# A change to a kernel

A Trainium2 kernel in raw Bass. Each change is traced through the code before it is run; then its result is given, and at the end why.

## The inputs

From the reference program:

~~~python
D_MODEL = 1024
BATCH = 1
SEQ = 128
DEPTH = 2
DEC_BATCH = 1
DEC_SEQ = 256
PAST_LEN = 128
F32 = jnp.float32
NEG = -1e30
GRID_W = 64
HEAD_DIM = 64
SCALE = HEAD_DIM ** -0.5
ROPE_BASE = 10000.0
EPS = 1e-6
HG_HEADS = 4
HG_DK = 64
HG_DV = 64
HG_W = HG_HEADS * HG_DK
HG_CHUNK = 16
WIN_HEADS = 6
WIN_KV = 2
WIN = 128
POOL_GROUPS = 4
POOL_GC = 64
POOL_W = POOL_GROUPS * POOL_GC
POOL_SIZES = (2, 4, 8, 16)
NA_HEADS = 4
NA_KH = 8
NA_KW = 16
NA_QW = 16
NA_SPAN = NA_QW + NA_KW
QBLK = 128
N_BRANCH = 4
BRANCH_W = (HG_W, WIN_HEADS * HEAD_DIM, POOL_W, NA_HEADS * HEAD_DIM)
MIX_W = sum(BRANCH_W)
IN_SIZES = (HG_W, HG_W, HG_W, HG_W, HG_W,
            WIN_HEADS * HEAD_DIM, WIN_KV * HEAD_DIM, WIN_KV * HEAD_DIM,
            POOL_W,
            NA_HEADS * HEAD_DIM, NA_HEADS * HEAD_DIM, NA_HEADS * HEAD_DIM)
IN_COLS = sum(IN_SIZES)
N_EXPERTS = 32
TOP_K = 4
D_EXPERT = 256
D_SHARED = 256
ROUTED_SCALE = 2.5
MOE_BLK = 128
~~~

The reference program's inputs, by name, type and shape:

~~~text
x_prompt: float32 [1, 128, 1024]
x_sample: float32 [1, 256, 1024]
cache_win_k: float32 [1, 2, 128, 2, 64]
cache_win_v: float32 [1, 2, 128, 2, 64]
cache_na_k: float32 [1, 2, 128, 4, 64]
cache_na_v: float32 [1, 2, 128, 4, 64]
state_hgrn: float32 [1, 2, 2, 4, 64, 64]
c: float32 [1, 1024]
c_ctx: float32 [1024]
w_mod: float32 [2, 1024, 6144]
b_mod: float32 [2, 6144]
norm1_g: float32 [2, 1024]
norm2_g: float32 [2, 1024]
w_in: float32 [2, 1024, 2944]
w_mgate: float32 [2, 1024, 4096]
b_mgate: float32 [2, 4096]
hg_lb: float32 [2, 2, 256]
hg_onorm: float32 [2, 64]
win_qn: float32 [2, 64]
win_kn: float32 [2, 64]
win_sink: float32 [2, 6]
pool_w: float32 [2, 4, 64, 64]
pool_scale: float32 [2, 256]
na_qn: float32 [2, 64]
na_kn: float32 [2, 64]
na_rpb: float32 [2, 4, 15, 31]
w_branch: float32 [2, 1152, 1024]
w_out: float32 [2, 1024, 1024]
w_router: float32 [2, 1024, 32]
b_router: float32 [2, 32]
w_eg: float32 [2, 32, 1024, 256]
w_eu: float32 [2, 32, 1024, 256]
w_ed: float32 [2, 32, 256, 1024]
w_sg: float32 [2, 1024, 256]
w_su: float32 [2, 1024, 256]
w_sd: float32 [2, 256, 1024]
~~~

## The kernel

This version passes the check below. Parts that the changes do not touch are left out, as marked.

~~~python
import concourse.bass as bass
from concourse import mybir
from contextlib import ExitStack
import itertools
F32 = mybir.dt.float32
ALU = mybir.AluOpType
ACT = mybir.ActivationFunctionType
AX = mybir.AxisListType
P = 128
D = 1024
KC = D // P
T = 384
NT = T // P
# ... lines 14 to 28 left out
DSLOT = 2 * D
# ... lines 30 to 33 left out
NBANK = 4
# ... lines 35 to 46 left out
for _n, _w in (("eps", 1), ("ones", 128), ("fold", NE),
               ("ident", 128), ("mask0", 128), ("mask1", 128), ("chunk", TC),
# ... lines 49 to 53 left out
CNA = CN["ident"][0]
class Cursor:
    def __init__(self, order):
        self.order, self.at = order, 0
    def next(self):
        i = self.order[self.at]
        self.at = (self.at + 1) % len(self.order)
        return i
    def restart(self, order=None):
        self.at = 0
        if order is not None:
            self.order = order
FULL = 8
EXTRA = 18
PAIR_KINDS = "fhhfh" * 3 + "fhhh"
def expert_plan():
    jobs, unit_of = [], [0] * NE
    full, half = 0, FULL
    for q, kind in enumerate(PAIR_KINDS):
        if kind == "f":
            jobs.append((full, (2 * q, 2 * q + 1)))
            unit_of[full] = 2 * q
            full += 1
# ... lines 77 to 81 left out
    assert full == FULL - 1 and half == NE
# ... lines 83 to 91 left out
LOOP_JOB = sum(units[0] < 2 * LOOP_PAIR for _, units in JOBS)
# ... lines 93 to 114 left out
START_MODS = [(0, b) for b in (2, 3, 0, 1)]
ATT_MODS = [[(0, b) for b in range(4, 11)], [(1, b) for b in range(6, 10)]]
GAP_MODS = [[(0, 11), (1, 2), (1, 3)], [(1, 10), (1, 11)]]
TAIL_MODS = [(1, 0), (1, 1)]
NORM_MODS = [(1, 4), (1, 5)]
def attention_fill(l):
    plan = (("6m7", "8m9", "amb", "cmd", "mem", "mf"),
            ("6m7", "89", "ab", "cd", "mem", "mf"))[l]
# ... lines 123 to 131 left out
def slot_plan():
    free, slots, jobs = list(range(NSLOT)), [], []
    for l in range(DEPTH):
# ... lines 135 to 140 left out
        def passing(n):
            for _ in range(n):
                take("once")
                give("once")
        passing(6 + (len(START_MODS) if l == 0 else len(TAIL_MODS) + len(NORM_MODS)))
# ... lines 146 to 174 left out
GROUPS = [(b, tr, c0, n, t) for b, groups in enumerate(PROJ) for tr, c0, n in groups
# ... lines 176 to 182 left out
def build(nc, A, O):
    ctx = ExitStack()
    with ctx:
        def sb(name, shape):
            return ctx.enter_context(nc.sbuf_tensor(name, shape, F32))
        def sem(name):
            return ctx.enter_context(nc.semaphore(name))
# ... lines 190 to 212 left out
        mod_pair = [mod_rows[:, :], uT_flat[:, 0:512]]
# ... lines 214 to 230 left out
        def ib(name, shape, dt):
            return ctx.enter_context(nc.sbuf_tensor(name, shape, dt))
# ... lines 233 to 236 left out
        key, at_extra, nextra, incl = (moe(NE, of=1) for _ in range(4))
# ... lines 238 to 240 left out
        unit_k, row_k, gate_k = (moe(NT * TOPK, of=1) for _ in range(3))
# ... lines 242 to 248 left out
        h2_d = nc.dram_tensor("h2_rows", [T, D], F32, kind="Internal").ap()
        sum_d = [nc.dram_tensor(f"expert_sums{b}", [2 * T, D // 2], F32, kind="Internal").ap() for b in range(2)]
# ... lines 251 to 266 left out
        QE, KE, QX, L, C, DD = (ar(2, T) for _ in range(6))
# ... lines 268 to 301 left out
        hN = ar(NT, D)
        XG = [ar(D), ar(D)] + [hN[:, t, :] for t in range(NT)]
        XT = [ar(KC, P), ar(KC, P)]
        Y = [ar(D // 2), ar(D // 2)]
# ... lines 306 to 315 left out
        XL = merged_flat[:, 4 * T:4 * T + D]
        row_hot = arena[:, used[0] - DSLOT - D:used[0] - DSLOT][:, 0:NT * TOPK * HB].rearrange("p (a b) -> p a b", b=HB)
# ... lines 318 to 323 left out
        acc = acc_flat.rearrange("p (t n) -> p t n", n=D)
        acc_second = merged_flat.rearrange("p (t n) -> p t n", n=D)
# ... lines 326 to 329 left out
        Ysh = acc_flat.rearrange("p (t n) -> p t n", n=D // 2)
        vb = [ctx.enter_context(nc.psum_tensor(f"vb{i}", [P, 512], F32)) for i in range(NBANK)]
        ab = [ctx.enter_context(nc.psum_tensor(f"ab{i}", [P, 512], F32)) for i in range(NBANK)]
# ... lines 333 to 336 left out
        ident = c_("ident")
        vfull = [sem(f"vfull{i}") for i in range(NBANK)]
        vfree = [sem(f"vfree{i}") for i in range(NBANK)]
        afull = [sem(f"afull{i}") for i in range(NBANK)]
        afree = [sem(f"afree{i}") for i in range(NBANK)]
# ... lines 342 to 345 left out
        mod_rows_ready = sem("mod_rows_ready")
# ... lines 347 to 427 left out
        acc_added = sem("both_sums_added")
# ... lines 429 to 454 left out
        def _(sp):
            cur = Cursor(SLOTS[0])
            def load(parts, s=None):
                s = cur.next() if s is None else s
                sp.wait_ge(freed[s], 1).then_inc(freed[s], -1)
                for dst, src in parts(slots[s]):
                    sp.dma_start(dst, src).then_inc(loaded[s], 32 // len(parts(slots[s])))
            def sums_back():
                sp.wait_ge(routed_done[0], 1).then_inc(routed_done[0], -1)
                for t in range(NT):
                    sp.dma_start(acc[:, t, :].rearrange("p (k n) -> p k n", k=2), acc_now[0][t]).then_inc(acc_in[t], 16)
            for l in range(DEPTH):
                cur.restart(SLOTS[l])
                def layer(name, l=l):
                    return A[name][bass.ds(l, 1)].rearrange("l a b -> (l a) b")
                def columns(name, b, w=512, l=l):
                    load(lambda s: [(s[:, 0:KC * w].rearrange("p (c n) -> p c n", c=KC),
                                     layer(name, l).rearrange("(p c) n -> p c n", c=KC)[:, :, 512 * b:512 * b + w])])
                def mods(which):
                    for lm, b in which:
                        columns("w_mod", b, l=lm)
# ... lines 476 to 484 stand in the diff
                    two, nb = PASSES[p], u // 4
                    if u % 8 == 0:
                        def rows(s):
                            at, parts = 0, []
                            for b in two:
                                y0, n = BRANCH_CHUNKS[b][0], len(BRANCH_CHUNKS[b])
                                parts.append((s[:, 512 * at:512 * (at + n)].rearrange("p (c n) -> p c n", c=n),
                                              layer("w_branch")[P * y0:P * (y0 + n), :].rearrange(
                                                  "(c p) n -> p c n", c=n)[:, :, 256 * nb:256 * nb + 512]))
                                at += n
                            return parts
                        load(rows)
                    load(lambda s: [(s[:, 2048 * k:2048 * (k + 1)].rearrange("p (c n) -> p c n", c=KC),
                                     layer("w_mgate").rearrange("(p c) n -> p c n", c=KC)[
                                         :, :, D * b + 256 * nb:D * b + 256 * nb + 256])
                                    for k, b in enumerate(two)])
                for u in range(0, EARLY_UNITS, 4):
                    branch_and_gate(0, u)
# ... lines 503 to 511 left out
                for kind, x in itertools.chain(*attention_fill(l)):
                    if kind == "mod":
                        mods([ATT_MODS[l][x]])
# ... lines 515 to 521 left out
                mods(GAP_MODS[l])
# ... lines 523 to 537 left out
                for x, (r, _) in enumerate(JOBS):
# ... lines 539 to 552 left out
        def _(pool):
# ... lines 554 to 644 left out
        def _(pe):
            v, a, sl = Cursor(range(NBANK)), Cursor(range(NBANK)), Cursor(SLOTS[0])
            release = []
            def mm(out, lhsT, rhs, start, stop, last=False):
                i = nc.tensor.matmul(out, lhsT, rhs, start=start, stop=stop, skip_group_check=True)
                if release and not last:
                    i.then_inc(release.pop(0), 1)
                return i
            def group(ring, body):
                b = ring.next()
                banks, full, free = (vb, vfull, vfree) if ring is v else (ab, afull, afree)
                pe.wait_ge(free[b], 1).then_inc(free[b], -1)
                last = body(banks[b])
                last.then_inc(full[b], 1)
            def slot():
                s = sl.next()
# ... lines 661 to 667 left out
            def run(out, pairs, chunks=False):
                for k, (x, y) in enumerate(pairs):
                    if chunks:
                        pe.wait_ge(h_ready, 1).then_inc(h_ready, -1)
                    last = mm(out, x, y, k == 0, k == len(pairs) - 1, k == len(pairs) - 1)
                return last
            def trans(bank, blocks):
                for k, x in enumerate(blocks):
                    last = nc.tensor.transpose(bank[:, P * k:P * k + P], x, ident)
                return last
            def mean_square():
                def squares(o):
                    for c in range(KC):
                        pe.wait_ge(sq_ready, 1).then_inc(sq_ready, -1)
                        last = mm(o[:, 0:T], c_("ones"), sq[:, c, :], c == 0, c == KC - 1, c == KC - 1)
# ... lines 683 to 686 left out
            def up(b, x, w):
                pe.wait_ge(vfree[b], 1).then_inc(vfree[b], -1)
                wu = w[:, :].rearrange("p (c k n) -> p c k n", c=KC, k=2)
                for c in range(KC):
                    for k in range(2):
                        last = mm(vb[b][HB * k:HB * k + HB, 0:2 * P], x(c), wu[:, c, k, :], c == 0, c == KC - 1, c == KC - 1)
# ... lines 693 to 696 left out
            def down(b, w, full=vfull[2:]):
                pe.wait_ge(at_ready, 1).then_inc(at_ready, -1)
                pe.wait_ge(vfree[2 + b], 1).then_inc(vfree[2 + b], -1)
                for i in range(2):
                    for k in range(2):
                        last = mm(vb[2 + b][HB * k:HB * k + HB, :], aT[b][:, HB * i:HB * i + HB],
                                  w[:, D * i + 512 * k:D * i + 512 * k + 512], i == 0, i == 1, i == 1)
                last.then_inc(full[b], 1)
            def turned(b, g):
                x = XL if b is None else XG[b]
# ... lines 707 to 712 left out
            for l in range(DEPTH):
                v.restart(), a.restart()
                def mod_block():
                    s, w = slot()
                    def block(o):
                        for c in range(KC):
                            q = 32 * (c % 4)
                            last = mm(o[q:q + 32, :], scT[:, c, :], wview(w)[:, c, :], c < 4, c >= 4, c == KC - 1)
                        return last
                    group(a, block)
                    release.append(freed[s])
                def mod_turned(rows=mod_rows):
                    pe.wait_ge(mod_rows_ready, 1).then_inc(mod_rows_ready, -1)
                    def fold(o):
                        for n in range(4):
                            last = mm(o[:, 2 * n:2 * n + 2], rows[:, P * n:P * n + P], c_("fold")[:, 0:2], True, True, True)
                        return last
                    group(v, fold)
                block_slot = {}
                def project(i):
                    b, tr, c0, n, t = GROUPS[i]
                    if b not in block_slot:
                        block_slot[b] = slot()
                    s, w = block_slot[b]
                    width = min(512, 2944 - 512 * b)
                    wv = w[:, 0:KC * width].rearrange("p (c n) -> p c n", c=KC)
                    o0 = c0 - 512 * b
                    if tr:
                        group(a, lambda o: run(o[:, 0:T], [(wv[:, c, o0:o0 + n], hT[:, c, :]) for c in range(KC)],
                                               chunks=i == 0))
                    else:
                        group(v if c0 == 768 else a,
                              lambda o: run(o[:, 0:n], [(hT[:, c, P * t:P * t + P], wv[:, c, o0:o0 + n])
# ... lines 746 to 759 stand in the diff
                    project(i)
                pe.wait_ge(vproj_done, 1).then_inc(vproj_done, -1)
                for r in range(2):
                    late = EARLY + LATE * r
                    for i in range(4):
                        project(late + i)
                    pe.wait_ge(rec_ready, 1).then_inc(rec_ready, -1)
                    for t in range(NT):
                        group(v, lambda o: trans(o, [L[:, pr, P * t:P * t + P] for pr in range(2)]))
                    project(late + 4)
                    pe.wait_ge(kdn_ready, 1).then_inc(kdn_ready, -1)
                    for t in ((0, 1, 2), (0, 2, 1))[r]:
                        pe.wait_ge(vx_ready, 1).then_inc(vx_ready, -1)
                        for pr in range(2):
                            def ds(o):
                                for h2 in range(2):
                                    h = 2 * pr + h2
                                    last = mm(o[64 * h2:64 * h2 + 64, :], kdN[:, t, 64 * h:64 * h + 64], VX[:, h, :],
# ... lines 778 to 782 left out
                    def pair_of_banks():
                        banks = [v.next(), v.next()]
# ... lines 785 to 787 left out
                    for t in range(NT):
                        banks = pair_of_banks()
                        for pr in range(2):
                            for h2 in range(2):
                                last = mm(vb[banks[h2]][:, P * pr:P * pr + P], KE[64 * h2:64 * h2 + 64, pr, P * t:P * t + P],
                                          QE[64 * h2:64 * h2 + 64, pr, P * t:P * t + P], True, True, True)
                                if pr == 1:
                                    last.then_inc(vfull[banks[h2]], 1)
                    for t in range(NT):
                        pe.wait_ge(att_ready, 1).then_inc(att_ready, -1)
                        banks = pair_of_banks()
                        for pr in range(2):
                            for h2 in range(2):
                                h = 2 * pr + h2
                                mm(vb[banks[h2]][:, P * pr:P * pr + P].rearrange("p (a b) -> p a b", b=HD), attS[t][:, h, :],
                                   nat[:, t, HD * h:HD * h + HD].unsqueeze(1).to_broadcast([P, 2, HD]), pr == 0, False)
                        for pr in range(2):
                            for g in range(4):
                                row = TC * t + 2 * g + (t > 0) + r
                                for h2 in range(2):
                                    q = slice(64 * h2, 64 * h2 + 64)
                                    last = mm(vb[banks[h2]][32 * g:32 * g + 32, P * pr:P * pr + P],
                                              QX[q, pr, P * t + 32 * g:P * t + 32 * g + 32],
                                              S[q, pr, row:row + 2, :].rearrange("p a b -> p (a b)"), False, True, True)
                                    if pr == 1 and g == 3:
                                        last.then_inc(vfull[banks[h2]], 1)
                pe.wait_ge(pooled_ready, 1).then_inc(pooled_ready, -1)
                for k in range(2):
                    def pmap(o):
                        for h2 in range(2):
                            q = slice(64 * h2, 64 * h2 + 64)
                            mm(o[q, 0:P], poolw[q, k, :], uT[q, k, 8:8 + P], True, True)
                            last = mm(o[q, P:T], poolw[q, k, :], uT[q, k, 152:152 + 256], True, True)
# ... lines 821 to 833 left out
                def branch_of(two, u):
# ... lines 835 to 839 left out
                    group(v, lambda o: run(o[:, 0:T], [(wbv[:, at + j, col:col + P], yT[:, y, :])
                                                       for j, y in enumerate(ys)]))
# ... lines 842 to 865 left out
                def scores(j):
                    at = [head_place(i)[:4] for i in PAIRS[j]]
                    for t in range(NT):
                        banks = [v.next(), v.next()]
                        for b in banks:
                            pe.wait_ge(vfree[b], 1).then_inc(vfree[b], -1)
                        for part in range(1 if t == 0 else 2):
                            for b, (qc, kc, cc, p0) in zip(banks, at):
# ... lines 874 to 876 left out
                                last = mm(vb[b][:, n0:n1], qkT[q, qc, P * t:P * t + P], keys, True, True, True)
                                if part == (t > 0):
                                    last.then_inc(vfull[b], 1)
# ... lines 880 to 882 left out
                def fill(step, open_mod):
                    for kind, x in step:
                        if kind == "unit":
                            gated(PASSES[0], x)
                        if open_mod:
                            mod_turned()
                        open_mod = kind == "mod"
                        if open_mod:
                            mod_block()
# ... lines 892 to 895 left out
                for j, pair in enumerate(PAIRS):
# ... lines 897 to 904 left out
                    def pv(o):
                        at = [head_place(i)[4:] for i in pair]
                        for m, (vcol, _, _, op) in enumerate(at):
                            mm(o[op:op + 64, 0:P], nat[:, 0, vcol:vcol + 64], pT[m][:, 0, :], True, True)
                        for t in (1, 2):
                            for k in range(3):
                                for m, (vcol, ccol, _, op) in enumerate(at):
                                    values = (nat[:, 1, vcol:vcol + 64], nat[:, 2, vcol:vcol + 64], vc[:, ccol:ccol + 64])[k]
                                    last = mm(o[op:op + 64, P * t:P * t + P], values, pT[m][:, 1 + 3 * (t - 1) + k, :],
# ... lines 914 to 925 left out
                for c in range(KC):
                    group(v, lambda o: run(o[:, 0:T], [(wview(wo[k // 4][1], 4)[:, k % 4, c:D:KC], merged[:, k, :])
# ... lines 928 to 930 left out
                for _ in range(2):
                    mod_block()
                mod_turned(mod_pair[0])
                for _ in GAP_MODS[l][2:]:
                    mod_block()
                mod_turned(mod_pair[1])
                def router(o):
                    for c in range(KC):
                        pe.wait_ge(h_ready, 1).then_inc(h_ready, -1)
                        q = NE * (c % 4)
                        last = mm(o[q:q + NE, 0:T], wr[:, c, :], hT[:, c, :], c < 4, c >= 4, c == KC - 1)
# ... lines 942 to 944 left out
                def scores_by_token(o):
                    for t in range(NT):
                        last = mm(o[:, NE * t:NE * t + NE], logits[:, P * t:P * t + P], c_("fold"), True, True, True)
                    return last
                group(a, scores_by_token)
                for _ in GAP_MODS[l][2:]:
                    mod_turned(mod_pair[0])
# ... lines 952 to 958 left out
                o = vb[3]
# ... lines 960 to 963 left out
                run(o[0:NE, P:P + 2], [(chosen[:, u, :], c_("ones")[:, 0:2]) for u in range(NT)]).then_inc(vfull[3], 1)
# ... lines 965 to 967 left out
                mm(vb[2][:, 0:NE], c_("token")[0:NE, 0:1].to_broadcast([NE, P]), at_rank, True, True, True).then_inc(vfull[2], 1)
# ... lines 969 to 971 left out
                mm(vb[1][:, 0:2 * NE], c_("ones")[0:NE, :], rank_rows, True, True, True).then_inc(vfull[1], 1)
# ... lines 973 to 978 left out
                def unit_tables(o):
                    n = NT * TOPK
                    for x in range(n):
                        for at, w in ((0, unit_token), (NUX, unit_weight)):
                            for k in range(2):
                                last = mm(o[HB * k:HB * k + HB, at:at + NUX], row_hot[:, x, :], w[:, x, :],
                                          x == 0 and at == 0, x == n - 1 and at > 0, x == n - 1 and at > 0)
                    return last
                for n in range(SHARED):
                    if n == TABLE_AFTER:
                        pe.wait_ge(entries_ready, 1).then_inc(entries_ready, -1)
                        b = a.next()
                        pe.wait_ge(afree[b], 1).then_inc(afree[b], -1)
                        unit_tables(ab[b]).then_inc(tables_full, 1)
# ... lines 993 to 995 left out
                    else:
                        down((n - 1) % 2, wd_, shared_full if n <= SHARED // 2 else vfull[2:])
# ... lines 998 to 1038 left out
                        flush()
                before = None
                for x, (_, units) in enumerate(JOBS):
                    if x == LOOP_JOB:
                        unit_down(*before)
                        before = None
                        flush()
                        late_jobs()
                    for u in units:
                        ends = u == units[0], u == units[-1]
                        unit_up(u, job_slot(l, x), *ends)
                        if before and u < NSTAT - 1:
                            unit_down(*before)
                        if u // 2 + 1 < NPAIR:
                            if u % 2 == 0:
                                rows_gathered(u // 2 + 1)
                            turned((u // 2 + 1) % DEEP, u % 2)
                        hidden(u % 2)
                        before = (u, job_down(x)) + ends
# ... lines 1058 to 1064 stand in the diff
                    for b in range(2):
                        pe.wait_ge(dloaded[w[b]], 16).then_inc(dloaded[w[b]], -16)
                    for k in range(2):
                        pe.wait_ge(vfree[2 + k], 1).then_inc(vfree[2 + k], -1)
                        for i in range(2):
                            for b in range(2):
                                last = mm(vb[2 + k][HB * b:HB * b + HB, :], aT[b][:, HB * i:HB * i + HB],
                                          dslots[w[b]][:, D * i + 512 * k:D * i + 512 * k + 512], i == 0, i == 1, i == 1)
                        last.then_inc(vfull[2 + k], 1)
                    release.extend([dfreed[w[0]], dfreed[w[1]]])
                last_pair_down()
                if l == 0:
                    mod_block()
# ... lines 1078 to 1098 stand in the diff
            f = nc.scalar.activation
            def empty(body):
                b = a.next()
                act.wait_ge(afull[b], 1).then_inc(afull[b], -1)
                body(ab[b]).then_inc(afree[b], 1)
            def tell(s):
                act.drain().then_inc(s, 1)
            def warm(fn):
                act.drain()
                f(warmed, c_("eps"), fn)
            for b in range(NBANK):
                act.sem_inc(afree[b], 1)
            act.dma_start(cT[:, :, :], A["cT"]).then_inc(c_loaded, 16)
            act.dma_start(xT[:, :, :], A["xT"]).then_inc(start_in, 16)
            act.dma_start(con[:, 0:CNA], A["con"][:, 0:CNA]).then_inc(start_in, 16)
            act.dma_start(bm[:, :, :].rearrange("p a b -> p (a b)"), A["bm"]).then_inc(params_in, 16)
            act.wait_ge(c_loaded, 16).then_inc(c_loaded, -16)
            act.wait_ge(scT_cleared, 1)
            f(scT[:, :, 0:2], cT[:, :, :], ACT.Silu)
            tell(silu_c_ready)
            for l in range(DEPTH):
# ... lines 1120 to 1125 left out
                        act.dma_start(dst, A[name][bass.ds(l, 1)].rearrange("l p n -> (l p) n"))\
                            .then_inc(late_params_in, 16)
                    act.dma_start(wr[:, :, :], A["w_router"][bass.ds(l, 1)].rearrange("l (p c) n -> (l p) c n", c=KC))\
                        .then_inc(late_params_in, 16)
                if l > 0:
                    late_params()
                def squares():
                    for c in range(KC):
                        act.wait_ge(x_ready, 1).then_inc(x_ready, -1)
                        f(sq[:, c, :], xT[:, c, :], ACT.Square).then_inc(sq_ready, 1)
                def root():
                    empty(lambda o: f(rstd[:, :], o[:, 0:T], ACT.Sqrt, bias=c_("eps"), scale=1.0 / D))
                    tell(root_ready)
                def shift(k):
                    for c in range(KC):
                        act.wait_ge(h_scaled, 1).then_inc(h_scaled, -1)
                        f(hT[:, c, 0:P], hT[:, c, 0:P], ACT.Identity, bias=mT[:, l, 3 * k, c, 0:1])
                        f(hT[:, c, P:T], hT[:, c, P:T], ACT.Identity, bias=mT[:, l, 3 * k, c, 1:2]).then_inc(h_ready, 1)
                def mod_row(rows=mod_rows[:, :]):
# ... lines 1145 to 1150 stand in the diff
                    f(lbw[:, 1:3, :], lbw[:, 1:3, :], ACT.Exp).then_inc(logf_ready, 1)
                    for _ in START_MODS:
# ... lines 1153 to 1158 stand in the diff
                act.wait_ge(shift_known, 1).then_inc(shift_known, -1)
                shift(0)
                if l == 0:
                    act.dma_start(con[:, CNA:CNW], A["con"][:, CNA:CNW]).then_inc(con_in, 16)
                    late_params()
                act.dma_start(sum_d[1], A["zeros"]).then_inc(sums_zeroed, 16)
                for dst, fn in ((qT, ACT.Copy), (sig[0], ACT.Sigmoid), (sig[1], ACT.Sigmoid)):
                    for pr in range(2):
                        empty(lambda o: f(dst[:, pr, :], o[:, 0:T], fn))
                tell(gates_in)
                def projected(i):
                    _, tr, c0, n, t = GROUPS[i]
                    if c0 in (1024, 1152):
                        empty(lambda o: f(gT[:, (c0 - 1024) // P, :], o[:, 0:T], ACT.Silu))
                    elif tr:
                        k = (c0 - 1920) // P
                        def padded(o):
                            f(uT[:, k, 8:8 + P], o[:, 0:P], ACT.Copy)
                            return f(uT[:, k, 152:152 + 256], o[:, P:T], ACT.Copy)
                        empty(padded)
                    else:
                        empty(lambda o: f(nat[:, t, nat_col(c0):nat_col(c0) + n], o[:, 0:n], ACT.Copy))
# ... lines 1181 to 1185 left out
                for r in range(2):
# ... lines 1187 to 1203 left out
                    for i, t in enumerate(((0, 1, 2), (0, 2, 1))[r]):
# ... lines 1205 to 1224 left out
                for k, c0 in enumerate((256, 896)):
# ... lines 1226 to 1237 left out
                for t in range(NT):
                    for k in range(2):
                        empty(lambda o: f(qkT[:, 4 * k:4 * k + 4, P * t:P * t + P],
                                          o[:, :].rearrange("p (a b) -> p a b", b=P), ACT.Copy))
                tell(qkt_ready)
                def exps(j):
                    for m, i in enumerate(PAIRS[j]):
                        act.wait_ge(exp_wanted, 1).then_inc(exp_wanted, -1)
                        k = 12 * (2 * (j % 2) + m)
                        for t, x in enumerate(scored[j % 2][m]):
# ... lines 1248 to 1250 left out
                def fill(step):
                    for kind, x in step:
                        if kind == "unit":
                            gates(PASSES[0], x)
                        else:
                            mod_row()
# ... lines 1257 to 1259 left out
                for j, pair in enumerate(PAIRS):
                    for m in range(2):
                        empty(lambda o: f(pT[m][:, 0:4, :], o[:, :].rearrange("p (a b) -> p a b", b=P), ACT.Copy))
                        empty(lambda o: f(pT[m][:, 4:7, :], o[:, 0:T].rearrange("p (a b) -> p a b", b=P), ACT.Copy))
# ... lines 1264 to 1270 left out
                    def out_of(o):
                        for i in pair:
                            yc, op = head_place(i)[6:]
                            last = f(yT[op:op + 64, yc, :], o[op:op + 64, 0:T], ACT.Copy)
# ... lines 1275 to 1283 left out
                for k in range(2):
                    mod_row(mod_pair[k])
                held = [a.next() for _ in GAP_MODS[l][2:]]
                shift(1)
                empty(lambda o: f(logits, o[:, 0:T], ACT.Copy))
                tell(logits_ready)
                for b in held:
                    act.wait_ge(afull[b], 1).then_inc(afull[b], -1)
                    f(mod_pair[0], ab[b][:, :], ACT.Copy).then_inc(afree[b], 1)
                    tell(mod_rows_ready)
                empty(lambda o: f(sc[:, :, :], o[:, 0:NT * NE].rearrange("p (a b) -> p a b", b=NE), ACT.Sigmoid))
                tell(sc_ready)
                for t in range(NT):
                    for g in range(2):
                        empty(lambda o: f(hN[:, t, 512 * g:512 * g + 512], o[:, :], ACT.Copy))
# ... lines 1299 to 1302 left out
                def silus(b):
                    act.wait_ge(hid_full[b], 1).then_inc(hid_full[b], -1)
                    return f(si[b], vb[b][:, 0:P], ACT.Silu)
                def transposed(b):
                    empty(lambda o: f(aT[b], o[:, 0:P], ACT.Copy))
                    tell(at_ready)
                def turned(b, g, ready=xt_ready, free=xg_free):
                    empty(lambda o: f(XT[b][:, 4 * g:4 * g + 4, :], o[:, :].rearrange("p (a b) -> p a b", b=P), ACT.Copy))
# ... lines 1311 to 1313 left out
                for n in range(SHARED):
                    b = n % 2
                    if n == TABLE_AFTER:
                        a.next()
                    if n < SHARED // 2:
                        silus(b)
                        f(ups[b], vb[b][:, P:2 * P], ACT.Copy).then_inc(vfree[b], 1)
# ... lines 1321 to 1323 left out
                    if 0 < n <= SHARED // 2:
                        act.wait_ge(shared_full[1 - b], 1).then_inc(shared_full[1 - b], -1)
                        f(Ysh[:, n - 1, :], vb[3 - b][:, :], ACT.Copy).then_inc(vfree[3 - b], 1)
# ... lines 1327 to 1334 left out
                def late_jobs():
                    act.wait_ge(jobs_act, 1).then_inc(jobs_act, -1)
                    with act.Fori(0, job_rounds(act)):
                        for g in range(2):
                            turned(1 - LOOP_PAIR % 2, g, late_xt_ready, late_rows_read)
                        for u in range(2):
                            silus(u).then_inc(si_ready, 1)
                        for u in range(2):
                            transposed(u)
                for u in range(NSTAT):
                    if u == 2 * LOOP_PAIR:
                        late_jobs()
                    silus(u % 2).then_inc(si_ready, 1)
                    if u // 2 + 1 < NPAIR:
                        turned((u // 2 + 1) % 2, u % 2)
                    transposed(u % 2)
                a.restart()
                act.wait_ge(routed_done[1], 1).then_inc(routed_done[1], -1)
                for t in range(NT):
# ... lines 1354 to 1361 stand in the diff
            v = Cursor(range(NBANK))
            vec = nc.vector
            def settle():
                dve.drain()
            def tell(s):
                dve.drain().then_inc(s, 1)
            def empty(body):
                b = v.next()
                dve.wait_ge(vfull[b], 1).then_inc(vfull[b], -1)
                body(vb[b]).then_inc(vfree[b], 1)
            for b in range(NBANK):
                dve.sem_inc(vfree[b], 1)
            for b in range(2):
                dve.sem_inc(gb_free, 1)
            vec.memset(scT[:, :, :], 0.0)
            tell(scT_cleared)
            for b in range(2):
                dve.sem_inc(yj_free[b], 1)
            for b in range(DEEP):
# ... lines 1381 to 1383 left out
            for l in range(DEPTH):
# ... lines 1385 to 1407 left out
                def modulated(lm, b):
                    def add(o):
                        bias = bm[:, lm, 8 * b:8 * b + 8].rearrange("p (a g) -> p a g", g=2)
                        at = 4 * (b % 2)
                        return vec.tensor_tensor(mT[:, lm, b // 2, at:at + 4, :], o[:, 0:8].rearrange("p (n x) -> p n x", x=2),
                                                 bias, ALU.add)
                    empty(add)
                def scales(k):
                    settle()
                    vec.scalar_tensor_tensor(modA[:, k, :, :], mT[:, l, 3 * k + 1, :, :], 1.0,
                                             s_(("g1", "g2")[k]).unsqueeze(2).to_broadcast([P, KC, 2]), ALU.add, ALU.mult)
                def inverse_root():
                    dve.wait_ge(root_ready, 1).then_inc(root_ready, -1)
                    vec.reciprocal(rstd[:, :], rstd[:, :])
                    settle()
                def norm(k):
                    for c in range(KC):
                        for g, (t0, t1) in enumerate(((0, P), (P, T))):
                            last = vec.scalar_tensor_tensor(hT[:, c, t0:t1], xT[:, c, t0:t1], modA[:, k, c, g:g + 1],
                                                            rstd[:, t0:t1], ALU.mult, ALU.mult)
                        last.then_inc(h_scaled, 1)
                inverse_root()
                if l == 0:
                    modulated(*START_MODS[0])
                    modulated(*START_MODS[1])
                scales(0)
                settle()
                norm(0)
                if l == 0:
                    modulated(*START_MODS[2])
                    modulated(*START_MODS[3])
                tell(shift_known)
                if l > 0:
                    for m in NORM_MODS:
                        modulated(*m)
                    vec.memset(c_("first"), 1.0)
                    settle()
                    vec.memset(c_("first")[:, 0:2 * T:CH], 0.0)
                vec.memset(uT[:, :, :], 0.0)
                vec.tensor_copy(lbl[:, 0, :], lb[:, bass.ds(l, 1), :].rearrange("p a b -> p (a b)"))
                settle()
                vec.tensor_scalar(lbl[:, 1, :], lbl[:, 0, :], -1.0, 1.0, ALU.mult, ALU.add)
                for t in range(NT):
                    empty(lambda o: vec.tensor_copy(nat[:, t, 0:256], o[:, 0:256]))
                tell(vproj_done)
                if l == 0:
                    dve.wait_ge(con_in, 16)
                dve.wait_ge(late_params_in, 80).then_inc(late_params_in, -80)
                dve.wait_ge(gates_in, 1).then_inc(gates_in, -1)
                for k in range(2):
                    vec.reduce_sum(parity[:, k:k + 1], c_("chunk")[:, k:TC:2], axis=AX.X)
                settle()
# ... lines 1460 to 1462 left out
                for r in range(2):
# ... lines 1464 to 1495 left out
                    for base, n, src in ((0, 8, None), (9, 16, s0)):
                        row = base + (n if r else 0)
                        if src is None:
# ... lines 1499 to 1502 left out
                    for t in ((0, 1, 2), (0, 2, 1))[r]:
                        b0, b1 = v.next(), v.next()
                        dve.wait_ge(vfull[b0], 1).then_inc(vfull[b0], -1)
                        dve.wait_ge(vfull[b1], 1).then_inc(vfull[b1], -1)
                        dve.sem_inc(vx_read, 1)
                        order = range(TC) if r == 0 else range(TC - 1, -1, -1)
                        for c in order:
                            row = TC * t + c + (t > 0)
                            for pr, b in ((0, b0), (1, b1)):
                                last = vec.scalar_tensor_tensor(
                                    S[:, pr, row + 1 - r, :], S[:, pr, row + r, :],
                                    tot[:, NCH * pr + TC * t + c:NCH * pr + TC * t + c + 1],
                                    vb[b][:, HD * c:HD * c + HD], ALU.mult, ALU.add)
# ... lines 1516 to 1528 left out
                    for t in range(NT):
                        banks = [v.next(), v.next()]
                        for b in banks:
                            dve.wait_ge(vfull[b], 1).then_inc(vfull[b], -1)
                        def heads_of(b, k):
                            return vb[b][:, 0:2 * P].rearrange("p (a b) -> p a b", b=P)[:, :, HD * k:HD * k + HD]
                        for h2, b in enumerate(banks):
# ... lines 1536 to 1541 left out
                        for h2, b in enumerate(banks):
# ... lines 1543 to 1620 left out
                def scaled(j):
                    if j >= 2:
                        dve.wait_ge(s_free, 1).then_inc(s_free, -1)
                    for t in range(NT):
                        for m, i in enumerate(PAIRS[j]):
# ... lines 1626 to 1637 left out
                    for m, i in enumerate(PAIRS[j]):
# ... lines 1639 to 1641 left out
                def normalised(j):
                    for m in range(2):
# ... lines 1644 to 1649 left out
                        for t, x in enumerate(scored[j % 2][m]):
                            vec.tensor_scalar(x, x, sbig[:, n + 4 + t:n + 5 + t], None, ALU.mult)
                        tell(p_ready)
                def fill(step, open_mod):
                    for kind, x in step:
                        if kind == "unit":
                            gated(0, x)
                        if open_mod is not None:
                            modulated(*ATT_MODS[l][open_mod])
# ... lines 1659 to 1669 left out
                for _ in range(2):
# ... lines 1671 to 1687 left out
                for m in GAP_MODS[l][0:2]:
                    modulated(*m)
                vec.memset(sbr[:, :, :], NEG)
                settle()
                for m in GAP_MODS[l][2:]:
                    modulated(*m)
# ... lines 1694 to 1706 left out
                dve.wait_ge(vfull[3], 1).then_inc(vfull[3], -1)
                pos = vb[3][:, 0:NT * NE].rearrange("p (a b) -> p a b", b=NE)
                cnt = vb[3][:, NT * NE:NT * NE + NE]
                experts, numbers = slice(0, NE), c_("jobs")[0:NE, 0:NE]
                vec.scalar_tensor_tensor(key[experts, :], cnt[experts, :], float(NE), numbers, ALU.mult, ALU.subtract)
                vec.scalar_tensor_tensor(key_of, vb[3][experts, P:P + 1], float(NE), c_("token")[experts, 0:1], ALU.mult, ALU.subtract)
# ... lines 1713 to 1723 left out
                vec.tensor_scalar(rank_rows[:, NE:2 * NE], ident[experts, experts], cap_of, None, ALU.mult)
                settle()
                vec.tensor_scalar(rank_rows[:, 0:NE], ident[experts, experts], unit_of_rank, None, ALU.mult)
                tell(rank_rows_ready)
                dve.wait_ge(vfull[2], 1).then_inc(vfull[2], -1)
                ranked = vb[2][0:1, 0:NE]
# ... lines 1730 to 1742 left out
                dve.wait_ge(vfull[1], 1).then_inc(vfull[1], -1)
                vec.tensor_copy(unit_and_cap, vb[1][:, 0:2 * NE]).then_inc(vfree[1], 1)
# ... lines 1745 to 1817 left out
                def weighted(b, g):
                    dve.wait_ge(si_ready, 1).then_inc(si_ready, -1)
                    vec.scalar_tensor_tensor(aa[b], vb[b][:, P:2 * P], g, si[b], ALU.mult, ALU.mult)\
                        .then_inc(vfree[b], 1)
                    tell(a_ready)
                def out_rows(b, dst):
                    dve.wait_ge(vfull[2 + b], 1).then_inc(vfull[2 + b], -1)
                    vec.tensor_copy(dst, vb[2 + b][:, :]).then_inc(vfree[2 + b], 1)
# ... lines 1826 to 1829 left out
                def unit_indices():
                    dve.wait_ge(tables_full, 1).then_inc(tables_full, -1)
                    o = ab[TABLE_BANK]
# ... lines 1833 to 1837 left out
                    vec.tensor_copy(unit_gate[:, :], o[:, NUX:2 * NUX]).then_inc(afree[TABLE_BANK], 1)
# ... lines 1839 to 1851 left out
                                weighted(b, unit_gate[:, bass.ds(2 * j + (NSTAT + b), 1)])
                            for b in range(2):
                                unit_rows(b)
                    weighted(u % 2, unit_gate[:, u:u + 1])
                    if u > 0 and u != 2 * LOOP_PAIR and u < NSTAT - 1:
                        unit_rows((u - 1) % 2)
                v.restart()
                vec.tensor_copy(last_token, row_index[:, NPAIR - 1:NPAIR])
                settle()
                for t in range(SHARED):
                    vec.tensor_scalar(last_hot[:, HB * t:HB * t + HB], c_("jobs")[:, 0:HB], last_token, -float(HB * t),
                                      ALU.subtract, ALU.is_equal)
                for k in range(2):
                    out_rows(k, Ylast[:, k, :])
                tell(last_rows_ready)
                if l == 0:
                    modulated(*TAIL_MODS[0])
                for t in range(NT):
                    dve.wait_ge(acc_in[t], 32).then_inc(acc_in[t], -32)
# ... lines 1871 to 1882 stand in the diff
                    add(ab[b]).then_inc(afree[b], 1)
                residual(5, take_sum)
                if l == 0:
                    modulated(*TAIL_MODS[1])
            tell(y_ready)
_OUTS = [("yT", (P, KC, T)), ("wk", (DEPTH, P, 128)), ("wv", (DEPTH, P, 128)), ("nk", (DEPTH, P, 256)),
         ("nv", (DEPTH, P, 256)), ("fin", (DEPTH, P, 256))]
def constants():
    import numpy as np
    con = np.zeros((P, CNW), np.float32)
    def put(name, x):
        con[:, CN[name][0]:CN[name][1]] = np.asarray(x, np.float32).reshape(P, -1)
    i = np.arange(P)
    put("ident", np.eye(P))
    same = i[:, None] // CH == i[None] // CH
    put("mask0", same & (i[:, None] <= i[None]))
    put("mask1", same & (i[:, None] >= i[None]))
    put("chunk", i[:, None] // CH == np.arange(TC)[None])
    put("first", np.broadcast_to(np.arange(2 * T) % CH != 0, (P, 2 * T)))
    qc = i % 64
    start = np.clip(qc - 8, 0, 48)[:, None]
    kc = np.arange(64)[None]
    put("nmask", np.where((kc >= start) & (kc < start + 16), 0.0, NEG))
    wm = np.zeros((P, 2, T), np.float32)
    qp = i[:, None] + P * np.arange(2)[None]
    wm[:, :, 0:256] = np.where(np.abs(np.arange(256)[None, None] - qp[:, :, None]) <= 128, 0.0, NEG)
# ... lines 1909 to 1913 left out
    for half, pos in enumerate((t // 64, t % 64)):
# ... lines 1915 to 1920 left out
    for g, size in enumerate((2, 4, 8, 16)):
# ... lines 1922 to 1928 left out
    put("eps", np.full((P, 1), EPS))
# ... lines 1930 to 1936 left out
def kernel(**inputs):
# ... lines 1938 to 1952 left out
    wm = a["w_mod"].reshape(L_, D, 6, P, KC)
    h["w_mod"] = np.swapaxes(wm, -1, -2).reshape(L_, D, 6 * D)
    bm = a["b_mod"].reshape(L_, 6, P, KC).transpose(0, 2, 1, 3)
    sink = np.concatenate([a["win_sink"], np.full((L_, 4), NEG, np.float32)], axis=1)
# ... lines 1957 to 1970 left out
    h["zeros"] = np.zeros((2 * T, D // 2), np.float32)
# ... lines 1972 to 1978 left out
    def down_tiles(w):
        return np.swapaxes(w.reshape(-1, 2, P, D), 1, 2).reshape(-1, P, DSLOT)
# ... lines 1981 to 1994 left out
    o = {k: r["out_" + k] for k, _ in _OUTS}
    y = np.transpose(o["yT"], (2, 0, 1)).reshape(T, D)
# ... lines 1997 to 2000 left out
~~~

## The check

Each version is built for the chip and then run in the instruction-level simulator with its race detector on. The run must end, and the outputs must be finite and agree with the reference within bounds. A version can fail by a data race, a semaphore race, a deadlock, NaN or inf, wrong values, a read of memory that it has not written, or a refusal by the build. The simulator fills memory that was never written with NaN and refuses most reads of bytes that still belong to an earlier tile.

## Change 1, to the kernel above

~~~diff
--- before.py
+++ after.py
@@ -476,9 +476,9 @@
                 if l == 0:
                     mods(START_MODS)
                 else:
-                    mods(TAIL_MODS)
+                    mods(TAIL_MODS[:1])
                     sums_back()
-                    mods(NORM_MODS)
+                    mods(TAIL_MODS[1:] + NORM_MODS)
                 for b in range(6):
                     columns("w_in", b, min(512, 2944 - 512 * b))
                 def branch_and_gate(p, u):
@@ -746,14 +746,17 @@
                                                         for c in range(KC)]))
                     if i + 1 == len(GROUPS) or GROUPS[i + 1][0] != b:
                         release.append(freed[s])
+                if l > 0:
+                    mod_block()
                 mean_square()
                 if l == 0:
                     for _ in START_MODS:
                         mod_block()
                         mod_turned()
                 else:
-                    for _ in NORM_MODS:
-                        mod_block()
+                    mod_block()
+                    mod_turned(mod_pair[1])
+                    mod_block()
                     for k in range(len(NORM_MODS)):
                         mod_turned(mod_pair[k])
                 for i in range(EARLY):
@@ -1058,7 +1061,6 @@
                 v.restart(), a.restart()
                 if l == 0:
                     sl.restart(SLOTS[1])
-                    mod_block()
                 def last_pair_down():
                     pe.wait_ge(at_ready, 2).then_inc(at_ready, -2)
                     w = [job_down(x) for x in (len(JOBS) - 2, len(JOBS) - 1)]
@@ -1078,21 +1080,20 @@
                     mod_turned(mod_pair[0])
                 flush()
                 pe.wait_ge(last_rows_ready, 1).then_inc(last_rows_ready, -1)
-                sums = [(v, v.next()) for _ in range(4)] + [(a, a.next()) for _ in range(4)]
+                sums = [(a, a.next()) for _ in range(4)] + [(v, v.next()) for _ in range(4)]
                 for c, (ring, b) in enumerate(sums):
                     bank, free = (vb[b], vfree[b]) if ring is v else (ab[b], afree[b])
                     pe.wait_ge(free, 1).then_inc(free, -1)
                     for k in range(2):
                         mm(bank[HB * k:HB * k + HB, 0:T], Ylast[:, k, c:D // 2:KC], last_hot, True, False)
-                for c, (ring, b) in enumerate(sums):
-                    bank, full = (vb[b], vfull[b]) if ring is v else (ab[b], afull[b])
-                    for t in range(NT):
-                        if c == 0:
-                            pe.wait_ge(acc_added, 1).then_inc(acc_added, -1)
-                        last = mm(bank[:, P * t:P * t + P], acc[:, t, c:D:KC], ident, False, t == NT - 1)
-                    last.then_inc(full, 1)
-                if l == 0:
-                    mod_turned(mod_pair[1])
+                for t in range(NT):
+                    pe.wait_ge(acc_added, 1).then_inc(acc_added, -1)
+                    for c, (ring, b) in enumerate(sums):
+                        bank, full = (vb[b], vfull[b]) if ring is v else (ab[b], afull[b])
+                        last = nc.tensor.matmul(bank[:, P * t:P * t + P], acc[:, t, c:D:KC], ident, start=False,
+                                                stop=t == NT - 1, is_transpose=True, skip_group_check=True)
+                        if t == NT - 1:
+                            last.then_inc(full, 1)
         @block.scalar
         def _(act):
             a = Cursor(range(NBANK))
@@ -1145,6 +1146,8 @@
                     empty(lambda o: f(rows, o[:, :], ACT.Copy))
                     tell(mod_rows_ready)
                 squares()
+                if l > 0:
+                    last_shift = a.next()
                 root()
                 if l == 0:
                     act.wait_ge(f_ready, 1).then_inc(f_ready, -1)
@@ -1153,6 +1156,9 @@
                         mod_row()
                     warm(ACT.Sigmoid)
                 else:
+                    act.wait_ge(afull[last_shift], 1).then_inc(afull[last_shift], -1)
+                    f(mod_pair[1], ab[last_shift][:, :], ACT.Copy).then_inc(afree[last_shift], 1)
+                    tell(mod_rows_ready)
                     warm(ACT.Sigmoid)
                     for k in range(len(NORM_MODS)):
                         mod_row(mod_pair[k])
@@ -1354,8 +1360,7 @@
                     act.dma_start(acc_second[:, t, :].rearrange("p (k n) -> p k n", k=2), acc_now[1][t])\
                         .then_inc(acc_in[t], 16)
                 if l == 0:
-                    for k in range(len(TAIL_MODS)):
-                        mod_row(mod_pair[k])
+                    mod_row(mod_pair[0])
                     warm(ACT.Sqrt)
         @block.vector
         def _(dve):
@@ -1871,12 +1876,12 @@
                     vec.tensor_tensor(acc[:, t, :], acc[:, t, :], acc_second[:, t, :], ALU.add)
                     tell(acc_added)
                 spare = Cursor(range(NBANK))
-                for _ in TAIL_MODS if l == 0 else ():
+                if l == 0:
                     spare.next()
                 left = list(range(KC))
                 def take_sum(add):
                     c = left.pop(0)
-                    if c < KC // 2:
+                    if c >= KC // 2:
                         return empty(add)
                     b = spare.next()
                     dve.wait_ge(afull[b], 1).then_inc(afull[b], -1)
~~~

### Trace

1. Hunks in order.
 - SP, layer 1: loads become TAIL_MODS[0], `sums_back()`, then TAIL_MODS[1] and both NORM_MODS.
 - PE, layer 1 head: one `mod_block()` before `mean_square()`, then `mod_block`, `mod_turned(mod_pair[1])`, `mod_block`, two `mod_turned`. Touches rings `a` and `v`, `mod_rows_ready` and slots.
 - PE tail: the `mod_block()` after `sl.restart(SLOTS[1])` is removed.
 - PE sums: `a` banks come first, loops are swapped, `is_transpose=True` is added, and the final `mod_turned(mod_pair[1])` is removed.
 - ACT head: `last_shift = a.next()` is reserved before `root()`, with a copy into `mod_pair[1]` afterwards.
 - ACT tail: one `mod_row` instead of two.
 - DVE tail: `spare` advances once, and `take_sum` sends c >= 4 to `spare` or `empty` the other way round.
 - `modulated(*TAIL_MODS[1])` after `residual(5, take_sum)` is not in any hunk.

2. Slot order. SP loads mods (1,0), (1,1), (1,4), (1,5) in layer 1. PE consumes one in the layer 0 tail after `sl.restart(SLOTS[1])`, and three at the layer 1 head. The order and the total of four match, and the `passing` count of 6 + 2 + 2 stays the same. The (1,0) block now follows `last_pair_down`, which uses the down slots, so the order of `sl` is not disturbed. Does `sums_back()` hold up the block that PE needs? It sits between (1,0) and (1,1), and (1,1) is now wanted only after the sums, so this cut agrees.

3. The `a` ring in the tail. PE restarts, and `mod_block` takes a0. The sums take a1, a2, a3, a0. ACT's `mod_row` drains a0 and raises `afree[0]`, so the fourth sum bank can be claimed. DVE's `spare` starts at 0, skips one, and gives 1, 2, 3, 0 for c = 0..3. These agree with `sums`, whose first four entries are the `a` ring.

4. The `v` ring in the tail. PE: `mod_turned(mod_pair[0])` takes v0, and the sums c = 4..7 take v1, v2, v3, v0. DVE: `v.restart()`, `modulated(*TAIL_MODS[0])` takes v0, and then the four `empty(add)` calls take v1, v2, v3, v0. The counts agree, and DVE's cursor is left at 1.

5. Swapped sum loops. `acc_added` is awaited once per t, three times as before. Each bank gets its opening matmuls from `Ylast` and then t = 0, 1, 2 in disjoint columns, and full is raised at t = 2. Does a transpose flag destroy the accumulation? The Trainium skill's page "PSUM — Partial Sum Buffer" says that transposes of 1- or 2-byte elements never accumulate. These operands are F32, and that page notes that an fp32 transpose does set the bits. It does not measure an fp32 add in transpose mode directly. The form `out, in, ident` is the one `nc.tensor.transpose` uses. No failure follows from a printed line, though this remains an uncertainty.

6. ACT at the layer 1 head. PE restarts `a`: `mod_block` takes a0, squares a1, NORM blocks a2 and a3. ACT takes `last_shift` as 0 if its ring is restarted in left-out lines; the passing version needs that, since its cursor was at 2 against PE's 0. `root()` then drains a1, the copy drains a0, and `mod_row` drains a2 and a3. These match. PE's wait in squares is fed by `x_ready`, which the residual produces before DVE reaches `modulated(*TAIL_MODS[1])`.

7. Reuse of `mod_pair[1]`. ACT writes it for the shift block, PE reads it in `mod_turned(mod_pair[1])`, and ACT rewrites it from a3. The a3 block is issued on PE after that read. The page "TensorE: Matmul & The Clock Gate" says MATMULs start and complete in program order, so `afull[3]` implies the read is over. That suspicion closes on `last.then_inc(full[b], 1)`.

8. The moved turn on the `v` ring. In the passing code `mod_turned(mod_pair[1])` stood in the layer 0 tail with PE's cursor at 1, so it filled v1. It now stands after `for l in range(DEPTH): v.restart(), a.restart()`. Which bank does it fill? The cursor is 0, and ACT's `root` drains the mean square from ring `a`, so `mean_square` does not advance `v`. It fills v0 and raises `vfull[0]`.

9. Its consumer. `modulated(*TAIL_MODS[1])` is still in DVE's layer 0 iteration, after the residual, with DVE's cursor at 1 (step 4). It waits on `vfull[1]`. The sum in v1 was already consumed, so `vfull[1]` is 0. The next fill of v1 is PE's `mod_turned(mod_pair[0])` for (1,4). Can that run while DVE waits? PE needs `mod_rows_ready` from ACT, and ACT needs only `afull[2]`. `vfree[1]` was returned by the sum's `empty`. So it runs, and DVE adds the (1,4) rows into the (1,1) place of `mT`. That is already wrong data, but not yet a stop.

10. Running onward. Suppose DVE restarts at the layer head in lines 1385 to 1407, as the passing version's cursors require (DVE 2, PE 0). PE fills v0, v1, v2 with turns and v3, v0, v1 with the three value projections (c0 == 768). DVE consumes v1, then v0, v1 for NORM_MODS, then v2, v3, v0 for `nat`. Each has a fill, and PE's second fills of v0 and v1 find their `vfree` returned. Both have done six. PE's next bank is v2 and DVE's next is v1, with `vfull[1]` at 0.

11. The recurrence. After `rec_ready`, PE fills v2, v3, v0 with the three transposes of `L`, then does `pe.wait_ge(kdn_ready, 1)`. The reader of those transposes and the teller of `kdn_ready` are in left-out lines; what PE fills through its `v` cursor is drained through DVE's cursor in all printed code. DVE's next ring read waits for `vfull[1]`. PE fills v1 only after `kdn_ready`, which names the data made from those transposes. Each then waits on the other.

12. If DVE has no restart there, its sequence is v1, v2, v3, v0, v1, v2. The last asks for a second v2 that PE has not filled at `vproj_done`, and PE then stands at `pe.wait_ge(vproj_done, 1)`. That also stops. A restart does not rescue the pairing either, because the displaced read at v1 precedes the layer head.

13. Weighing. The slot order, ring `a` and the `mod_pair` reuse hold. The certain fault is the ring mismatch: PE turns (1,1) into v0 while DVE waits for it in v1. Misread modulation values come first in time, but values are compared only after the run ends. No unordered access was found, because every bank access still passes through its own full and free semaphores. The one-bank offset should leave PE and DVE waiting on each other in layer 1, so the forecast is a deadlock, with wrong values second should left-out lines realign the rings.

Verdict before the run: it deadlocks (chance of passing: 6 in 100).

### Result

The version deadlocked.

~~~text
DeadlockException: Deadlock detected!
simulate(): machine quiescent with 5 timeline(s) still parked — deadlock:
  Core 0: DVE waits for PE, PE waits for DVE.
  The program has branches, so an instruction said to be still to come may never run.
  Core 0: DVE is stuck at I-13628 (EventSemaphore, just before kernel.py:1499): vfull1 (Sem101) is 0 and must be >= 1. PE I-7224 (Matmult, kernel.py:649) would add 1, but comes 4 instructions after I-7220, where PE is stuck; 31 more instructions would add to it.
  Core 0: PE is stuck at I-7220 (EventSemaphore, just before kernel.py:649): kdn_ready (Sem149) is 0 and must be >= 1. DVE I-13634 (Drain, just before kernel.py:1504) would add 1, but comes 6 instructions after I-13628, where DVE is stuck; 1 more instruction would add to it.
  Core 0: PL is stuck at I-3343 (EventSemaphore, just before kernel.py:583): pooled_sequence_and_room_ready (Sem162) is 0 and must be >= 1. ACT I-11313 (Drain, just before kernel.py:1186) would add 1, but comes 48 instructions after I-11267, where ACT is stuck.
  Core 0: ACT is stuck at I-11267 (EventSemaphore, just before kernel.py:1216): vx_read_by_the_state_products (Sem151) is 0 and must be >= 1. DVE I-13640 (EventSemaphore, just before kernel.py:1517) would add 1, but comes 12 instructions after I-13628, where DVE is stuck; 5 more instructions would add to it.
  ... the rest is left out
~~~

## Trying a fix

Steps 8, 9 and 11 found it: PE turns (1,1) into v0, while `modulated(*TAIL_MODS[1])` reads v1. The one-bank offset leaves DVE at `vfull1` 0 and PE at `kdn_ready` 0. The DVE read must follow the turn into layer 1.

~~~diff
--- before.py
+++ after.py
@@ -1442,4 +1442,6 @@
                     modulated(*START_MODS[2])
                     modulated(*START_MODS[3])
+                else:
+                    modulated(*TAIL_MODS[1])
                 tell(shift_known)
                 if l > 0:
@@ -1888,6 +1890,4 @@
                     add(ab[b]).then_inc(afree[b], 1)
                 residual(5, take_sum)
-                if l == 0:
-                    modulated(*TAIL_MODS[1])
             tell(y_ready)
 _OUTS = [("yT", (P, KC, T)), ("wk", (DEPTH, P, 128)), ("wv", (DEPTH, P, 128)), ("nk", (DEPTH, P, 256)),
~~~

With the likely left-out restart, DVE in layer 1 reads v0 for (1,1), v1 and v2 for `NORM_MODS`, then v3, v0, v1 for `nat`, exactly as PE fills them. The (1,1) values reach `mT` before `shift_known`. The later ring positions shift by one on both sides. The main risk is the hidden numerical question of step 5, whether the fp32 transposes add onto the `Ylast` products; a later fixed bank is a smaller one. Chance of passing: 80 in 100.

The patched version passed the check.

The pass confirms that the rings pair again and that, in the simulator, the fp32 transposes add onto the `Ylast` products within bounds; the patched version was not run on a chip. The patch cures the fault and gives up no part of the change. The try took the DVE restart from left-out lines, which the pass fits. Neither hunk was tested alone.

## Why change 1 failed

A take on a shared ring must name the same bank as its fill. Where a bank is named only by its cursor, moving the fill across a `restart()` without its take breaks the pair unless the two cursors happen to agree. The rule comes from the code's cursors and decrementing waits. Before the change, the turn and the read of (1,1) both stood in the layer 0 tail with both cursors at 1. A chip would also hang, since these are real semaphore waits (not run).

The trace in hindsight. Steps 8, 9 and 11 decided it, and they hold. Steps 6, 10 and 11 rested on left-out lines (the ACT and DVE restarts, the reader of the transposes). DVE's stop after PE has passed `vproj_done` fits the DVE restart and rules out step 12's alternative. The misplaced (1,4) rows of step 9 are a second effect of the same offset, which the message does not report; the patched version lacks it, because (1,1) is read from v0. The fp32 transpose accumulation of step 5 remains in the patched version. It gave values within bounds, but a simulator pass does not settle it for a chip.

To carry over. When a producer's turn on a shared bank ring moves across a `restart()`, check that the consumer's matching take moved across its own restart too, and recount both cursors up to the next mutual wait.
